# A change to a kernel

A Trainium2 kernel in Tile. Each change is traced through the code before it is run; then its result is given, and at the end why.

## The inputs

From the reference program:

~~~python
D_MODEL = 1024
BATCH = 1
SEQ = 512
DEPTH = 2
GRID_W = 64
CTX_LEN = 256
HEAD_DIM = 64
H_ATT = 6
H_KV = 2
H_RET = 4
H_SSD = 6
SSD_GROUPS = 2
SSD_STATE = 128
SSD_CONV = 5
D_ATT = H_ATT * HEAD_DIM
D_KV = H_KV * HEAD_DIM
D_RET = H_RET * HEAD_DIM
D_SSD = H_SSD * HEAD_DIM
D_XBC = D_SSD + 2 * SSD_GROUPS * SSD_STATE
D_MIX = D_ATT + D_RET + D_SSD
D_FF = 4 * D_MODEL
IN_SPLITS = (D_ATT, D_KV, D_KV, D_RET, D_RET, D_RET, D_RET, D_SSD, D_XBC, 2 * H_SSD)
D_IN = sum(IN_SPLITS)
Q_BLOCK = 128
CHUNK = 128
ROPE_THETA = 10000.0
EPS = 1e-6
F32 = jnp.float32
kernel_name = 'hybrid_parallel_heads_dit_block'
_first_inputs = setup_inputs
_narrow_inputs = setup_inputs
~~~

The reference program's inputs, by name, type and shape:

~~~text
x: float32 [1, 512, 1024]
c: float32 [1, 1024]
ctx: float32 [1, 256, 1024]
c_ctx: float32 [1024]
w_mod: float32 [2, 1024, 6144]
b_mod: float32 [2, 6144]
norm_g: float32 [2, 4, 1024]
w_in: float32 [2, 1024, 2956]
w_out: float32 [2, 1024, 1024]
q_norm_g: float32 [2, 64]
k_norm_g: float32 [2, 64]
ret_decay_logit: float32 [2, 2, 4]
ret_gn_g: float32 [2, 256]
ret_gn_b: float32 [2, 256]
ssd_conv_w: float32 [2, 5, 896]
ssd_conv_b: float32 [2, 896]
ssd_dt_bias: float32 [2, 2, 6]
ssd_a_log: float32 [2, 2, 6]
ssd_d: float32 [2, 6]
ssd_norm_g: float32 [2, 384]
w_ff1: float32 [2, 1024, 4096]
w_ff2: float32 [2, 4096, 1024]
~~~

## The kernel

This version passes the check below. Parts that the changes do not touch are left out, as marked.

~~~python
from contextlib import ExitStack
import numpy as np
import concourse.bass as bass
import concourse.tile as tile
from concourse import mybir
from concourse._compat import with_exitstack
F32 = mybir.dt.float32
F32R = mybir.dt.float32r
F16 = mybir.dt.float16
I32 = mybir.dt.int32
BF16 = mybir.dt.bfloat16
AF = mybir.ActivationFunctionType
ALU = mybir.AluOpType
AX = mybir.AxisListType
PSUM = bass.MemoryType.PSUM
DRAM = bass.MemoryType.DRAM
D = 1024
SEQ = 512
CTX = 256
TOK = SEQ + CTX
DEPTH = 2
KC = D // 128
FF = 4 * D
GRID_W = 64
THETA = 10000.0
EPS = 1e-6
C_ID, C_TU, C_TL, C_COS, C_SIN, C_END = 0, 128, 256, 384, 640, 896
REL = 256
QA, KA, VA, QR, KR, VR, GR, Z0, XBC, DT0 = 0, 384, 512, 640, 896, 1152, 1408, 1664, 2048, 2944
R_B, R_G, R_CW, R_CB, R_SG, R_END = 0, 48, 80, 115, 122, 125
P_QG, P_KG, P_DTB, P_AL, P_RD, P_SD, P_END = 0, 64, 128, 140, 152, 160, 166
# ... lines 32 to 52 left out
def bc(ap, axis, n):
    a = ap.unsqueeze(axis)
    shape = list(a.shape)
    shape[axis] = n
    return a.broadcast_to(shape)
def run(gen, n=99):
    for _ in range(n):
        if next(gen, 0) == 0:
            break
# ... lines 62 to 91 left out
):
    nc = tc.nc
    V, S, G, T = nc.vector, nc.scalar, nc.gpsimd, nc.tensor
    def dump(name, ap):
        if dbg is not None and name in dbg:
            nc.sync.dma_start(dbg[name], ap)
    cp = ctx.enter_context(tc.tile_pool(name="cp", bufs=1))
    sm = ctx.enter_context(tc.tile_pool(name="sm", bufs=2))
    wp = ctx.enter_context(tc.tile_pool(name="wp", bufs=1))
    pp = ctx.enter_context(tc.tile_pool(name="pp", bufs=2, space=PSUM))
    dp = ctx.enter_context(tc.tile_pool(name="dp", bufs=1, space=DRAM))
    def pA(shape, name):
        return pp.tile(shape, F32, tag="pa", name=name)
    def pB(shape, name):
        return pp.tile(shape, F32, tag="pb", name=name)
    def pC(shape, name):
        return pp.tile(shape, F32, tag="pc", name=name)
    ident = cp.tile([128, 128], F32, name="ident")
    nc.sync.dma_start(ident, cst_d[:, C_ID : C_ID + 128])
    sel = cp.tile([128, 4], F32, name="sel")
# ... lines 112 to 115 left out
    for n in (2, 4):
        grp[n] = cp.tile([128, n], F32, name=f"grp{n}")
# ... lines 118 to 120 left out
    epsc = cp.tile([128, 1], F32, name="epsc")
    G.memset(epsc, EPS)
    onehot = cp.tile([128, 12], F32R, name="onehot")
    V.tensor_tensor(onehot, ident[:, 0:12], ident[:, 32:44], ALU.add)
    def transpose(o, i):
        T.transpose(o, i, ident[: i.shape[0], : i.shape[0]])
    def rsqrt(y, xin, n, use):
        h = sm.tile([128, n], F32, tag=f"rh_{use}", name="rq_h", bufs=2 if use in ("x", "qk") else 1)
        t = sm.tile([128, n], F32, tag=f"rt_{use}", name="rq_t", bufs=2 if use in ("x", "qk") else 1)
        i = t.bitcast(I32)
        V.tensor_single_scalar(i, xin.bitcast(I32), 1, ALU.arith_shift_right)
        V.tensor_scalar(y.bitcast(I32), i, -1.0, float(0x5F3759DF), ALU.mult, ALU.add)
        V.tensor_scalar(h, xin, -0.5, None, ALU.mult)
        for _ in range(3):
            if n == 1:
                V.scalar_tensor_tensor(t, y, h, y, ALU.mult, ALU.mult)
            else:
                V.tensor_tensor(t, y, y, ALU.mult)
                V.tensor_tensor(t, t, h, ALU.mult)
            V.scalar_tensor_tensor(y, t, 1.5, y, ALU.add, ALU.mult)
    def rsqrt_mean(y, ssum, use, D=D, n=1):
        h = sm.tile([128, n], F32, tag=f"mh_{use}", name="rm_h", bufs=3 if n == 1 else 1)
        t = sm.tile([128, n], F32, tag=f"mt_{use}", name="rm_t", bufs=3 if n == 1 else 1)
        S.activation(t, ssum, AF.Sqrt, scale=1.0 / D, bias=epsc)
        V.tensor_scalar(h, ssum, -0.5 / D, -0.5 * EPS, ALU.mult, ALU.add)
        V.reciprocal(y, t)
        if n == 1:
            V.scalar_tensor_tensor(t, y, h, y, ALU.mult, ALU.mult)
        else:
            V.tensor_tensor(t, y, y, ALU.mult)
            V.tensor_tensor(t, t, h, ALU.mult)
        V.scalar_tensor_tensor(y, t, 1.5, y, ALU.add, ALU.mult)
    def softplus(y, xin, n):
        e = sm.tile([128, n], F32, tag="sp_e", name="sp_e", bufs=1)
        s = sm.tile([128, n], F32, tag="sp_s", name="sp_s", bufs=1)
        q = sm.tile([128, n], F32, tag="sp_q", name="sp_q", bufs=1)
# ... lines 157 to 168 left out
    def wraw(src, shape, name):
        r = wp.tile([128, 1024], F32, tag="wr", name=f"wr_{name}", bufs=3)
        v = r[:, : shape[1] * shape[2]].rearrange("p (a b) -> p a b", a=shape[1])
        for s_ap, c0, n0 in src:
            nc.sync.dma_start(v[:, :, c0 : c0 + n0], s_ap)
        return v
    def wunit(src, shape, name, lo_eng=None, pool=None):
        h = (pool or wp).tile([128, 2144 if pool is None else 2048], F32R, tag="wh", name=f"wh_{name}", bufs=2 if name[:2] == "o1" and pool else 1 if pool else 3)
        l = (pool or wp).tile([128, 2144 if pool is None else 2048], F32R, tag="wl", name=f"wl_{name}", bufs=2 if name[:2] == "o1" and pool else 1 if pool else 3)
# ... lines 178 to 187 left out
    def wcols(w, k0, cols):
        return lambda a0, an: [(krows(w, k0 + a0, an, c, n), o, n) for c, o, n in cols]
    def krows(w, k0, kn, c0, cn):
        return w[k0 * 128 : (k0 + kn) * 128, c0 : c0 + cn].rearrange("(k p) n -> p k n", p=128)
    crow = sm.tile([R_END, 128], F32, tag="prow", name="crow", bufs=1)[0:16]
# ... lines 193 to 196 left out
    craw = sm.tile([128, 16], F32, tag="craw", name="craw")
    cth = sm.tile([128, 16], F32, tag="cth", name="cth")
    S.activation(craw, cps, AF.Copy, scale=0.5)
    S.activation(cth, craw, AF.Tanh)
    csil = cp.tile([128, KC, 2], F32, name="csil")
    V.scalar_tensor_tensor(csil.rearrange("p k v -> p v k"), cth.rearrange("p (v k) -> p v k", v=2), 1.0,
                           craw.rearrange("p (v k) -> p v k", v=2), ALU.add, ALU.mult)
    chl = cp.tile([128, KC, 4], F32R, name="chl")
    V.tensor_copy(chl[:, :, 0:4:2], csil)
    V.tensor_tensor(chl[:, :, 1:4:2], csil, chl[:, :, 0:4:2].bitcast(F32), ALU.subtract)
    grow = [dp.tile([2, 2, D], F32, name=f"grow{l}") for l in range(DEPTH)]
    pcol = [cp.tile([128, R_END], F32, name=f"pcol{l}") for l in range(DEPTH)]
    abc = [cp.tile([128, 4, KC, 2], F32, name=f"abc{l}") for l in range(DEPTH)]
    def load_pcol(l):
        r = sm.tile([R_END, 128], F32, tag="prow", name=f"prow{l}", bufs=1)
# ... lines 212 to 224 left out
    def mod_cols(l, sec, q, nrow):
# ... lines 226 to 233 left out
        t = sm.tile([128, 2, 4], F32, tag="mc_t", name=f"mc{l}_{sec}")
# ... lines 235 to 239 left out
        else:
            u = sm.tile([128, 4, 4], F32, tag="mc_u", name=f"mu{l}_{sec}")
# ... lines 242 to 251 left out
        else:
# ... lines 253 to 255 left out
            r = sm.tile([R_END, 128], F32, tag="prow", name=f"grow{l}_{sec}", bufs=1)[:8]
# ... lines 257 to 260 left out
    def mod_exact(l, sec, raw, row):
        q = pB([2, 512], f"mq{l}_{sec}")
        for k in range(KC):
            v = raw(f"m{l}_{sec}_{k}")
            nc.sync.dma_start(v, w_mod[l, k * 128 : (k + 1) * 128, sec * 512 : (sec + 1) * 512])
            T.matmul(q, csil[:, k, :], v, start=k == 0, stop=k == KC - 1)
            yield
        r = row([2, 512], f"mr{l}_{sec}")
        S.activation(r, q, AF.Copy)
        mod_cols(l, sec, r, 2)
    def mod_whole(l, sec, row):
        q = pB([2, 512], f"mq{l}_{sec}")
        for u in range(4):
            r = wraw(wcols(w_mod[l], 0, [(sec * 512, 0, 512)])(2 * u, 2), (128, 2, 512), f"m{l}_{sec}_{u}")
            for k in range(2):
                T.matmul(q, csil[:, 2 * u + k, :], r[:, k], start=u + k == 0, stop=u + k == 4)
            if u == 3:
                r = row([2, 512], f"mr{l}_{sec}")
                S.activation(r, q, AF.Copy)
            yield
        mod_cols(l, sec, r, 2)
# ... lines 282 to 318 left out
    def cond_cols(n):
        m = 128 // n
        K = D // m
        r = sm.tile([R_END, 128], F32, tag="prow", name="crow_g", bufs=1)
# ... lines 323 to 327 left out
        a = sm.tile([128, 2 * K], F32, tag=f"cg_a{n}", name="cg_a", bufs=1)
        t = sm.tile([128, 2 * K], F32, tag="cg_t", name="cg_t", bufs=1)
        S.activation(a, q, AF.Copy, scale=0.5)
# ... lines 331 to 333 left out
    def mod_groups(secs, acc, cs):
        n = len(secs)
        m = 128 // n
        for k in range(D // m):
            if k % 2 == 0:
                r2 = wp.tile([128, 1024], F32, tag="wr", name=f"wr_mg{secs[0][0]}_{secs[0][1]}_{k}", bufs=3).rearrange(
# ... lines 340 to 355 left out
        r = sm.tile([128, 2, 4, n], F32, tag="mg_r", name=f"mg{secs[0][0]}_{secs[0][1]}", bufs=1)
# ... lines 357 to 360 left out
    def gate_row(pool, l, which, stream):
        g = pool.tile([128, D], F32, tag="gate", name=f"gr{l}{which}{stream}")
        nc.sync.dma_start(g, grow[l][which, stream].partition_broadcast(128))
        return g
    def norm_stat(src, junk, root=True):
        ss = sm.tile([128, 1], F32, tag="nss", name="nss", bufs=3)
        rs = sm.tile([128, 1], F32, tag="nrs", name="nrs", bufs=3)
        S.activation(junk, src, AF.Square, accum_out=ss)
        if root:
            rsqrt_mean(rs, ss, "n")
            return rs
        V.tensor_scalar(ss, ss, 1.0 / D, EPS, ALU.mult, ALU.add)
        rsqrt(rs, ss, 1, "x")
        return rs
    def modulate(q, xv, tt, l, which, hT, lo_eng=None, ks=(0, KC), cut=KC // 2):
        st = 0 if tt < 4 else 1
        for k in range(*ks):
            A = abc[l][:, 2 * which, k, st : st + 1]
            B = abc[l][:, 2 * which + 1, k, st : st + 1]
# ... lines 380 to 387 left out
    def norm_tile(src, xh, tt, l, which, hT, lo_eng=None, half_bank=None):
        rs = norm_stat(src, xh)
        S.activation(xh, src, AF.Copy, scale=rs)
        if half_bank:
            q = [half_bank([128, 4, 128], f"nps{j}") for j in range(2)]
            q = [q[k // 4][:, k % 4, :] for k in range(KC)]
        else:
            q = pA([128, KC, 128], "nps")
            q = [q[:, k, :] for k in range(KC)]
        for k in range(KC):
            transpose(q[k], xh[:, k * 128 : (k + 1) * 128])
        modulate(q, xh.rearrange("p (k t) -> p k t", k=KC), tt, l, which, hT, lo_eng)
    def mm3(o, a, b, first, last):
        T.matmul(o, a[0], b[0], start=first, stop=False)
        T.matmul(o, a[0], b[1], start=False, stop=False)
        T.matmul(o, a[1], b[0], start=False, stop=last)
    xmid = [dp.tile([TOK, D], F32, name=f"xmid{l}") for l in range(DEPTH)]
    xend = dp.tile([TOK, D], F32, name="xend")
    def rows(ap, tt):
        return ap[tt * 128 : (tt + 1) * 128, :]
    def x_in(l, tt):
        if l == 0:
            return rows(x[0], tt) if tt < 4 else rows(xctx[0], tt - 4)
        return rows(xend, tt)
    def tiles(pool, name, n=6):
        return (pool.tile([128, n, KC, 128], F32R, tag="bigh", name=f"{name}_h"),
                pool.tile([128, n, KC, 128], F32R, tag="bigl", name=f"{name}_l"))
    def big(pool, name, ntok=TOK):
        return (pool.tile([128, KC, ntok], F32R, tag="bigh", name=f"{name}_h"),
                pool.tile([128, KC, ntok], F32R, tag="bigl", name=f"{name}_l"))
    def kv_unit(l):
        return wunit(wcols(w_in[l], 0, [(KA, 0, 256), (DT0, 256, 12)]), (128, 8, 268), f"kv{l}")
    def xbc_unit(l, js, eng=None):
        n = 128 * len(js)
        return wunit(wcols(w_in[l], 0, [(XBC + js[0] * 128, 0, n)]), (128, 8, n), f"xbc{l}{js[0]}", eng)
    def mixers(l, mp, hT, alloc_mix, kvw=None):
        wc = l < DEPTH - 1
        NQ = 6 if wc else 4
        NT = NQ * 128
        t3 = lambda shape, name, dt=F32: mp.tile(shape, dt, tag="t3", name=f"{name}{l}", bufs=4)
        u3 = lambda shape, name, dt=F32: mp.tile(shape, dt, tag="u3", name=f"{name}{l}", bufs=6)
        n9 = lambda shape, name, dt=F32: mp.tile(shape, dt, tag="n9", name=f"{name}{l}", bufs=2)
        m6 = lambda shape, name, dt=F32: mp.tile(shape, dt, tag="m6", name=f"{name}{l}", bufs=3)
        s1 = lambda shape, name, dt=F32: mp.tile(shape, dt, tag="s1", name=f"{name}{l}", bufs=3)
        par = pars[l]
        cst = mp.tile([128, C_END - C_TU], F32, tag="cst", name=f"cst{l}")
# ... lines 434 to 438 left out
        rel = mp.tile([128, REL], F32, tag="rel", name=f"rel{l}")
        nc.sync.dma_start(rel, rel_d)
        qad = dp.tile([TOK, 384], F32, name=f"qad{l}")
        kad = dp.tile([TOK, 128], F32, name=f"kad{l}")
        vad = dp.tile([TOK, 128], F32, name=f"vad{l}")
        qrd = dp.tile([TOK, 256], F32, name=f"qrd{l}")
        krd = dp.tile([TOK, 256], F32, name=f"krd{l}")
        vrd = dp.tile([TOK, 256], F32, name=f"vrd{l}")
        sgd = dp.tile([TOK, 256], F32, name=f"sgd{l}")
        szd = dp.tile([TOK, 384], F32, name=f"szd{l}")
        ssdd = dp.tile([TOK, 384], F32, name=f"ssdd{l}")
        attd = dp.tile([384, TOK], F32, name=f"attd{l}")
        tv = lambda d, n=6: d[0 : n * 128].rearrange("(t p) c -> p t c", p=128)
        v3 = lambda ap: ap.rearrange("p (h d) -> p h d", d=64)
        v4 = lambda ap: ap.rearrange("p (h x d) -> p h x d", x=2, d=32)
        hh, hl = hT
        def tm_group(name, n, cols, nt, consume, banks=(pB,), us=None):
            us = us or [wunit(wcols(w_in[l], 4 * u, cols), (128, 4, n), f"{name}{l}{u}", G if name == "qa" else None) for u in range(2)]
            for tt in range(nt):
                q = banks[tt % len(banks)]([128, 512], f"{name}p{l}{tt}")
                for k in range(KC):
                    u, i = divmod(k, KC // len(us))
                    mm3(q[:, :n], (hh[:, tt, k, :], hl[:, tt, k, :]), (us[u][0][:, i, :], us[u][1][:, i, :]), k == 0, k == KC - 1)
                consume(tt, q)
                yield
        def stage(n, name):
            return mp.tile([128, 512], F32, tag="st", name=f"st_{name}{l}", bufs=3)[:, :n]
        def rope(st, t, nh):
            t2 = s1([128, 384], "rp")[:, : nh * 64]
            sv = sinv[:, t].rearrange("p (x d) -> p x d", x=2)
            G.tensor_tensor(v4(t2)[:, :, :, 0:16], v4(st)[:, :, :, 16:32], bc(sv[:, :, 0:16], 1, nh), ALU.mult)
            G.tensor_tensor(v4(t2)[:, :, :, 16:32], v4(st)[:, :, :, 0:16], bc(sv[:, :, 16:32], 1, nh), ALU.mult)
            G.tensor_tensor(v3(st), v3(st), bc(cosv[:, t], 1, nh), ALU.mult)
            G.tensor_tensor(st, st, t2, ALU.add)
        def qk_norm(q, st, t, nh, goff, ms=None):
            n = nh * 64
            late = ms is not None
            if not late:
                ms = sm.tile([128, 8], F32, tag="qk_m", name="qk_m")[:, :nh]
                rs = sm.tile([128, 8], F32, tag="qk_r", name="qk_r")[:, :nh]
# ... lines 479 to 489 left out
        dtr = cp.tile([128, 6, 12], F32, tag="dtr", name=f"dtr{l}")
        kvr = {}
        kvt = m6([128, 6, 256], "kvt")
        def c_kv(t, q):
            if t % 3 == 0 and l == 0:
                kvr[t // 3] = kvt[:, t : t + 3, :]
            elif t % 3 == 0:
                kvr[t // 3] = wp.tile([128, D], F32, tag="wr", name=f"kvr{l}{t}", bufs=3)[:, 0:768].rearrange(
                    "p (t c) -> p t c", t=3)
            S.activation(kvr[t // 3][:, t % 3, :], q[:, 0:256], AF.Copy)
            V.tensor_tensor(dtr[:, t, :], q[:, 256:268], par[:, P_DTB : P_DTB + 12], ALU.add)
# ... lines 501 to 505 left out
        def kv_post():
            for i in range(2):
# ... lines 508 to 511 left out
                ms = sm.tile([128, 3, 2], F32, tag="km", name=f"km{l}{i}")
                rs = sm.tile([128, 3, 2], F32, tag="kr", name=f"kr{l}{i}")
# ... lines 514 to 524 left out
        def mod_secs(*secs):
            if l == 0:
                for s in secs:
                    yield from (mod_whole if s in (6,7,8,9,) else mod_split)(0, s, lambda shape, name: mp.tile([128, 512], F32, tag="fcol", name=name)[: shape[0]])
        def chain(*gens):
            for g in gens:
                yield from g
        mods_gen = mod_secs(*range(4, 10))
        dtv = mp.tile([128, 6, 12], F32, tag="dtv", name=f"dtv{l}")
        la = mp.tile([128, 6, 12], F32, tag="la", name=f"la{l}")
        fcol = mp.tile([128, 512], F32, tag="fcol", name=f"fcol{l}")[:, :384].rearrange("p (t c) -> p t c", t=6)
        wst = mp.tile([128, 6, 12], F32, tag="wst", name=f"wst{l}")
        dec = mp.tile([128, 6, 12], F32, tag="dec", name=f"dec{l}")
        expf = mp.tile([128, 6, 12], F32, tag="expf", name=f"expf{l}")
        ncol = mp.tile([128, 6, 12], F32, tag="ncol", name=f"ncol{l}")
        frow = u3([128, TOK], "frow", F32R)
        def decays():
            softplus(dtv.rearrange("p a b -> p (a b)"), dtr.rearrange("p a b -> p (a b)"), 72)
            ea = sm.tile([128, 12], F32, tag="ea", name=f"ea{l}")
# ... lines 544 to 567 left out
        BT, CT = {}, {}
# ... lines 569 to 608 left out
        for js in ((3, 4), (5, 6), (0, 1), (2,)):
            h, lo = kvw[1] if js[0] == 3 and len(kvw) > 1 else xbc_unit(l, js)
            for i, j in enumerate(js):
# ... lines 612 to 615 left out
                if j == 5:
                    decays()
        y_tok = n9([128, 6, 384], "y_tok")
        gfb = {}
        def ssd_mask(g):
            q = pA([128, 6, 128], f"G{l}{g}")
            for t in range(NQ):
                T.matmul(q[:, t, :], BT[g][:, tcol(t) : tcol(t) + 128], CT[g][:, tcol(t) : tcol(t) + 128], start=True, stop=True)
            gfb[g] = m6([128, 2, 6, 128], f"gfb{g}")
            V.tensor_tensor(gfb[g][:, 0, :NQ], q[:, :NQ], bc(triu, 1, NQ), ALU.mult)
            V.tensor_tensor(gfb[g][:, 1, :NQ], q[:, :NQ], gfb[g][:, 0, :NQ], ALU.subtract)
        mats = {}
        def ssd_head_a(h):
            g = h // 3
            gf = gfb[g]
            a = t3([128, 6, 128], f"a{h}")
            for d in range(2):
                r = 6 * d + h
                qf = pA([128, 6, 128], f"F{l}{h}{d}")
                qv = qf.rearrange("p a b -> p (a b)")
                oh = onehot[:, r : r + 1].broadcast_to([128, 128])
                T.matmul(qv[:, 0:512], oh, frow[:, 0:512], start=True, stop=True)
                if wc:
                    T.matmul(qv[:, 512:768], oh, frow[:, 512:768], start=True, stop=True)
                for t in range(NQ):
                    if d == 0:
                        S.activation(a[:, t, :], qf[:, t, :], AF.Identity, bias=ncol[:, t, r : r + 1])
                    else:
                        V.scalar_tensor_tensor(a[:, t, :], qf[:, t, :], ncol[:, t, r : r + 1], a[:, t, :], ALU.add, ALU.min)
            S.activation(a[:, :NQ], a[:, :NQ], AF.Exp)
            tb = t3([128, 6, 128], f"tb{h}")
            G.tensor_tensor(tb[:, :NQ], gf[:, 1, :NQ], bc(dtv[:, :NQ, 6 + h], 2, 128), ALU.mult)
            for t in range(NQ):
                V.scalar_tensor_tensor(tb[:, t, :], gf[:, 0, t, :], dtv[:, t, h : h + 1], tb[:, t, :], ALU.mult, ALU.add)
            G.tensor_tensor(tb[:, :NQ], tb[:, :NQ], a[:, :NQ], ALU.mult)
            mats[h] = tb
        def ssd_head_b(h):
            o = 64 * (h % 2)
            xc = slice((h // 2) * 128, (h // 2 + 1) * 128)
            for t0, t1 in ((0, 4), (4, 6))[: 2 if wc else 1]:
                q = pC([128, t1 - t0, 128], f"yi{l}{h}{t0}")
                for t in range(t0, t1):
                    T.matmul(q[:, t - t0, :], mats[h][:, t, :], xs_tok[:, t, xc], start=True, stop=True)
                yv = y_tok[:, t0:t1, h * 64 : (h + 1) * 64]
                V.tensor_tensor(yv, yv, q[:, :, o : o + 64], ALU.add)
        sst = [mp.tile([128, 6, 64], F32, tag=f"S{d}", name=f"S{l}{d}") for d in range(2)]
        orders = ([4, 5, 0, 1, 2, 3], [5, 4, 3, 2, 1, 0])
        def ssd_state(i):
            for d in range(2):
# ... lines 665 to 668 left out
                if i < 5:
                    vw = s1([128, 6, 64], "vw")
                    V.tensor_tensor(vw, v3(xs_tok[:, t]), bc(wst[:, t, hs], 2, 64), ALU.mult)
                if i > 0 and (wc or t < 4):
                    q = pC([128, 6, 64], f"in{l}{d}{i}")
                    for g in range(2):
                        T.matmul(f2(q[:, 3 * g : 3 * g + 3, :]), CT[g][:, tcol(t) : tcol(t) + 128],
                                 f2(st[:, 3 * g : 3 * g + 3, :]), start=True, stop=True)
                    yv = v3(y_tok[:, t])
                    for h in range(6):
                        V.scalar_tensor_tensor(yv[:, h, :], q[:, h, :], expf[:, t, 6 * d + h : 6 * d + h + 1], yv[:, h, :],
                                               ALU.mult, ALU.add)
                if i < 5:
                    q = pC([128, 6, 64], f"ds{l}{d}{i}")
                    for g in range(2):
                        T.matmul(f2(q[:, 3 * g : 3 * g + 3, :]), b_tok[:, t, g * 128 : (g + 1) * 128],
# ... lines 685 to 691 left out
        qss = mp.tile([128, 6, 6], F32, tag="qss", name=f"qss{l}")
        qrs = mp.tile([128, 6, 6], F32, tag="qrs", name=f"qrs{l}")
        G.memset(qss, 1.0)
        def c_qa(t, q):
            st = stage(384, f"qa{t}")
            qk_norm(q[:, 0:384], st, t, 6, P_QG, qss[:, t, :])
            nc.sync.dma_start(tv(qad)[:, t, :], st)
        def c_krv(t, q):
            st = stage(512, f"krv{t}")
            S.activation(st, q, AF.Copy)
            if t < 4:
                rope(st[:, 0:256], t, 4)
            nc.sync.dma_start(tv(krd)[:, t, :], st[:, 0:256])
            nc.sync.dma_start(tv(vrd)[:, t, :], st[:, 256:512])
        def c_qg(t, q):
            st = stage(512, f"qg{t}")
            th = s1([128, 384], f"th{t}")[:, 0:256]
            S.activation(st[:, 0:256], q[:, 0:256], AF.Copy)
            S.activation(th, q[:, 256:512], AF.Tanh, scale=0.5)
            S.activation(st[:, 256:512], q[:, 256:512], AF.Copy, scale=0.5)
            V.scalar_tensor_tensor(st[:, 256:512], th, 1.0, st[:, 256:512], ALU.add, ALU.mult)
            nc.sync.dma_start(tv(sgd)[:, t, :], st[:, 256:512])
            if t < 4:
                rope(st[:, 0:256], t, 4)
            nc.sync.dma_start(tv(qrd)[:, t, :], st[:, 0:256])
        def c_z(t, q):
            st = stage(384, f"zt{t}")
            hz = s1([128, 384], f"zh{t}")
            S.activation(st, q[:, 0:384], AF.Tanh, scale=0.5)
            S.activation(hz, q[:, 0:384], AF.Copy, scale=0.5)
            V.scalar_tensor_tensor(st, st, 1.0, hz, ALU.add, ALU.mult)
            nc.sync.dma_start(tv(szd)[:, t, :], st)
        fill = chain(tm_group("qa", 384, [(QA, 0, 384)], NQ, c_qa), tm_group("z", 384, [(Z0, 0, 384)], NQ, c_z))
        ssd_mask(0)
        ssd_head_a(0)
        ssd_mask(1)
        nf = [1, 1, 1, 1, 1, 1, 1, 1, 1, 1, 1, 1] if wc else [1, 1, 1, 1, 1, 1, 1, 1, 1, 1, 1, 1]
        for h in range(6):
            run(fill, nf[2 * h])
            if h < 5:
                ssd_head_a(h + 1)
            run(fill, nf[2 * h + 1])
            ssd_state(h)
            if h == 0:
                for t in range(NQ):
                    (G, V)[t % 2].tensor_tensor(v3(y_tok[:, t]), v3(xs_tok[:, t]), bc(par[:, P_SD : P_SD + 6], 2, 64), ALU.mult)
            ssd_head_b(h)
        run(fill)
        ssq = sm.tile([128, 6], F32, tag="ssq", name=f"ssq{l}")
        rq = sm.tile([128, 6], F32, tag="rqs", name=f"rqs{l}")
        G.memset(ssq, 1.0)
        for t in range(NQ):
            sz = s1([128, 384], f"sz{t}")
            nc.sync.dma_start(sz, tv(szd)[:, t, :])
            yv = y_tok[:, t, :]
            G.tensor_tensor(yv, yv, sz, ALU.mult)
            S.activation(sz, yv, AF.Square, accum_out=ssq[:, t : t + 1])
        V.tensor_scalar(ssq, ssq, 1.0 / 384, EPS, ALU.mult, ALU.add)
        rsqrt(rq, ssq, 6, "ssd")
        for t in range(NQ):
            S.activation(y_tok[:, t, :], y_tok[:, t, :], AF.Copy, scale=rq[:, t : t + 1])
        nc.sync.dma_start(tv(ssdd, NQ), y_tok[:, :NQ, :])
        def dup_T(d, h, nt, nm):
            dd = t3([128, 6, 2, 64], f"dd{nm}")
            for j in range(2):
                nc.sync.dma_start(dd[:, :nt, j, :], tv(d, nt)[:, :, h * 64 : (h + 1) * 64])
            q = pA([128, TOK], f"dT{nm}{l}")
            for t in range(nt):
                transpose(q[:, t * 128 : (t + 1) * 128], dd[:, t].rearrange("p a b -> p (a b)"))
            return q[:, : nt * 128]
        def stack_k(d, h, nm):
            q = dup_T(d, h, 6, f"k{nm}")
            k1 = u3([128, TOK], f"k1{nm}", F32R)
            S.activation(k1, q, AF.Copy, scale=0.125)
            V.scalar_tensor_tensor(k1[64:128], q[64:128], 0.125, k1[64:128].bitcast(F32), ALU.mult, ALU.subtract)
            return k1
        def split_q(d, h, nm):
            q = dup_T(d, h, NQ, f"q{nm}")
            qh = u3([128, TOK], f"qh{nm}", F32R)
            ql = u3([128, TOK], f"ql{nm}", F32R)
            S.activation(qh[:, :NT], q, AF.Copy)
            V.tensor_tensor(ql[:, :NT], q, qh[:, :NT].bitcast(F32), ALU.subtract)
            return qh, ql
        vraw = t3([128, 6, 128], "vraw")
        nc.sync.dma_start(vraw, tv(vad))
        vat = n9([128, 6, 2, 128], "vat", F32R)
        vr4 = vraw.rearrange("p t (h d) -> p t h d", d=64)
# ... lines 779 to 781 left out
        qsv = qss.rearrange("p a b -> p (a b)")
        V.tensor_scalar(qsv, qsv, 1.0 / 64, EPS, ALU.mult, ALU.add)
        rsqrt(qrs.rearrange("p a b -> p (a b)"), qsv, 36, "qa")
        def att_prep(h):
            if h % 3 == 0:
                ak[h // 3] = stack_k(kad, h // 3, f"a{h // 3}")
            aq[h] = split_q(qad, h, f"a{h}")
        def att_head(h):
            hk = h // 3
            k1 = ak[hk]
            qh, ql = aq[h]
            den = sm.tile([128, 6], F32, tag="den", name=f"den{l}{h}")
            mx = sm.tile([128, 6], F32, tag="mx", name=f"mx{l}{h}")
            odd = h % 2
            main, other = (slice(64, 128), slice(0, 64)) if odd else (slice(0, 64), slice(64, 128))
            for tp in range(NQ // 2):
                k0, nk = (0, 6) if tp < 2 else (4, 2)
                PT = [m6([128, 2, 3, 256], f"PT{h}{tp}{i}", F32R) for i in range(2 if nk == 6 else 1)]
                for t in (2 * tp, 2 * tp + 1):
                    qc = slice(t * 128, (t + 1) * 128)
                    q = pA([128, nk * 128], f"s{l}{h}{t}")
                    for b0 in range(0, nk * 128, 512):
                        b1 = min(b0 + 512, nk * 128)
                        kk = k1[:, k0 * 128 + b0 : k0 * 128 + b1]
                        T.matmul(q[:, b0:b1], qh[:, qc], kk, start=True, stop=False)
                        T.matmul(q[:, b0:b1], ql[:, qc], kk, start=False, stop=True)
                    V.tensor_reduce(mx[:, t : t + 1], q, AX.X, ALU.max, negate=True)
                    p = t3([128, nk, 128], f"P{h}{t}")
                    pf = p.rearrange("p a b -> p (a b)")
                    V.tensor_tensor(mx[:, t : t + 1], mx[:, t : t + 1], qrs[:, t, h : h + 1], ALU.mult)
                    S.activation(pf, q, AF.Exp, bias=mx[:, t : t + 1], scale=qrs[:, t, h : h + 1], accum_out=den[:, t : t + 1])
                    V.reciprocal(den[:, t : t + 1], den[:, t : t + 1])
                    if t % 2:
                        S.activation(pf, pf, AF.Copy, scale=den[:, t : t + 1])
                    else:
                        V.tensor_scalar(pf, pf, den[:, t : t + 1], None, ALU.mult)
                    dc = slice((t % 2) * 128, (t % 2 + 1) * 128)
                    for i in range(len(PT)):
                        n = min(nk, 3)
                        q2 = pC([128, n, 128], f"pt{l}{h}{t}{i}")
                        for kt in range(n):
                            transpose(q2[:, kt, :], p[:, 3 * i + kt, :])
                        S.activation(PT[i][:, 0, :n, dc], q2, AF.Copy)
                        V.tensor_tensor(PT[i][:, 1, :n, dc], q2, PT[i][:, 0, :n, dc].bitcast(F32), ALU.subtract)
                o = pC([128, 256], f"pv{l}{h}{tp}")
                for kt in range(nk):
                    for j in range(2):
                        T.matmul(o, vat[:, k0 + kt, hk, :], PT[kt // 3][:, j, kt % 3, :], start=kt == 0 and j == 0,
                                 stop=kt == nk - 1 and j == 1)
                f = s1([128, 256], f"fo{h}{tp}")[main]
                S.activation(f, o[other], AF.Copy)
                V.tensor_tensor(f, f, o[main], ALU.add)
                nc.sync.dma_start(attd[h * 64 : (h + 1) * 64, tp * 256 : (tp + 1) * 256], f)
                yield
        lg = sm.tile([128, 8], F32, tag="lg", name=f"lg{l}")
        ng = sm.tile([128, 8], F32, tag="ng", name=f"ng{l}")
        nlg = sm.tile([128, 8], F32, tag="nlg", name=f"nlg{l}")
        lgc = sm.tile([128, 4], F32, tag="lgc", name=f"lgc{l}", bufs=1)
        g128 = sm.tile([128, 4], F32, tag="g128", name=f"g128{l}", bufs=1)
        kwt = sm.tile([128, 4, 2], F32, tag="kwt", name=f"kwt{l}", bufs=1)
# ... lines 842 to 845 left out
        V.tensor_copy(lgc[64:128], lg[64:128, 4:8])
        S.activation(g128, lgc, AF.Exp, scale=128.0)
        V.tensor_scalar(kwt[:, :, 0], lg[:, 0:4], rel[:, 127:128], None, ALU.mult)
        V.tensor_scalar(kwt[:, :, 1], nlg[:, 4:8], rel[:, 0:1], None, ALU.mult)
# ... lines 850 to 852 left out
        def ret_decay(h):
            W = n9([128, 2304], f"W{h}")
            V.tensor_scalar(W[:, 256:384], rel[:, 0:128], nlg[:, 4 + h : 5 + h], None, ALU.mult)
            V.scalar_tensor_tensor(W[:, 0:128], rel[:, 0:128], lg[:, h : h + 1], W[:, 256:384], ALU.mult, ALU.min)
            S.activation(W[:, 0:128], W[:, 0:128], AF.Exp)
            S.activation(W[:, 128:256], rel[:, 128:256], AF.Exp, scale=lgc[:, h : h + 1])
            rw[h] = W
        def ret_prep(h):
            W = rw[h]
            dup = [t3([128, 6, 2, 64], f"dd{i}r{h}") for i in "kq"]
            for dd, d, nt in ((dup[0], krd, 6), (dup[1], qrd, NQ)):
                for j in range(2):
                    nc.sync.dma_start(dd[:, :nt, j, :], tv(d, nt)[:, :, h * 64 : (h + 1) * 64])
            kw = W[:, 1152:1920].rearrange("p (t x d) -> p t x d", t=6, x=2)
            G.tensor_tensor(kw, dup[0], bc(bc(kwt[:, h], 1, 6), 3, 64), ALU.mult)
# ... lines 868 to 874 left out
            q2 = u3([128, TOK], f"q2{h}")
            S.activation(kT[:, :NT], ps[0][0:64, :NT], AF.Copy, scale=0.125)
            S.activation(qT[:, :NT], ps[1][0:64, :NT], AF.Copy)
            t128 = lambda ap: ap[:, :NT].rearrange("p (t c) -> p t c", c=128)
# ... lines 879 to 881 left out
        def ret_head(h):
            kT, kw = rk[h]
            qT, q2 = rqq[h]
            W = rw[h]
# ... lines 886 to 889 left out
            R = W[:, 384:1152].rearrange("p (t c) -> p t c", t=6)
            for t0, t1 in ((0, 4), (4, 6))[: 2 if wc else 1]:
                q = pC([128, t1 - t0, 128], f"rs{l}{h}{t0}")
                for t in range(t0, t1):
                    ts = slice(t * 128, (t + 1) * 128)
                    T.matmul(q[:, t - t0], kT[:, ts], qT[:, ts], start=True, stop=True)
                V.tensor_tensor(R[:, t0:t1], q, bc(W[:, 0:128], 1, t1 - t0), ALU.mult)
            ds = pC([128, 6, 64], f"rd{l}{h}")
            for t in range(6):
                T.matmul(ds[:, t], kw[:, t].rearrange("p a b -> p (a b)"), v[:, t], start=True, stop=True)
            yield
            st = mp.tile([128, 6, 64], F32, tag=f"S{h % 2}", name=f"rst{l}{h}")
# ... lines 902 to 911 left out
            yield
            y = pB([128, 6, 64], f"ry{l}{h}")
            for t in range(NQ):
                T.matmul(y[:, t], R[:, t], v[:, t], start=True, stop=False)
# ... lines 916 to 919 left out
            var = sm.tile([128, 6], F32, tag="var", name=f"var{l}{h}")[:, :NQ]
            rs = sm.tile([128, 6], F32, tag="grs", name=f"grs{l}{h}")[:, :NQ]
            S.activation(sq, y[:, :NQ], AF.Square)
            V.tensor_reduce(var, sq, AX.X, ALU.add)
            if True and h == 3:
                rsqrt_mean(rs, var, "gn", 64, NQ)
            else:
                V.tensor_scalar(var, var, 1.0 / 64, EPS, ALU.mult, ALU.add)
                rsqrt(rs, var, NQ, "gn")
            d = ry[pr][:, :NQ, h % 2, :]
            V.tensor_tensor(d, y[:, :NQ], bc(rs, 2, 64), ALU.mult)
# ... lines 931 to 934 left out
        def ret_gain(h):
            hs = slice(h * 64, (h + 1) * 64)
            gb = s1([128, 2, 64], f"gb{h}")
            for i, ap in enumerate((ret_gn_g[l], ret_gn_b[l])):
                nc.sync.dma_start(gb[:, i], ap[hs].partition_broadcast(128))
            a, b = (ryt[h % 2][:, c : c + 384].rearrange("p (t d) -> p t d", d=64)[:, :NQ] for c in (768, 1152))
            nc.sync.dma_start(a, tv(sgd, NQ)[:, :, hs])
            G.tensor_tensor(b, a, bc(gb[:, 1], 1, NQ), ALU.mult)
            G.tensor_tensor(a, a, bc(gb[:, 0], 1, NQ), ALU.mult)
            gs[h] = (a, b)
        def centre_v(h):
            v = vrr[:, :, h * 64 : (h + 1) * 64]
            mu = sm.tile([128, 6], F32, tag="mu", name=f"mu{l}{h}")
            V.tensor_reduce(mu, v, AX.X, ALU.add)
            V.tensor_scalar(mu, mu, 1.0 / 64, None, ALU.mult)
            V.tensor_tensor(v, v, bc(mu, 2, 64), ALU.subtract)
        def put(kc, q, scale=None, lo_eng=None):
            hi = mh[:, kc, :NT]
            S.activation(hi, q, AF.Copy, scale=1.0 if scale is None else scale)
            if scale is None:
                (lo_eng or V).tensor_tensor(ml[:, kc, :NT], q, hi.bitcast(F32), ALU.subtract)
            else:
                V.scalar_tensor_tensor(ml[:, kc, :NT], q, scale, hi.bitcast(F32), ALU.mult, ALU.subtract)
        def put_tok(kc, f):
            q = pA([128, TOK], f"sT{l}{kc}")
            for t in range(NQ):
                transpose(q[:, t * 128 : (t + 1) * 128], f[:, t, :])
            put(kc, q[:, :NT], None if kc < 5 else pcol[l][:, R_SG + kc - 5 : R_SG + kc - 4])
        def put_ssd(j):
            f = t3([128, 6, 128], f"fr{j}")
            nc.sync.dma_start(f[:, :NQ], tv(ssdd, NQ)[:, :, j * 128 : (j + 1) * 128])
            put_tok(5 + j, f)
        def put_att(j):
            f = t3([128, TOK], f"fa{j}")
            nc.sync.dma_start(f[:, :NT], attd[j * 128 : (j + 1) * 128, :NT])
            put(j, f[:, :NT], None, G)
        fill = chain(tm_group("krv", 512, [(KR, 0, 512)], 6, c_krv, (pB, pC)),
                     tm_group("qg", 512, [(QR, 0, 256), (GR, 256, 256)], NQ, c_qg), mods_gen)
        att_prep(0)
        for h in range(6):
            if h < 5:
                att_prep(h + 1)
            else:
                ret_decay(0)
            for _ in att_head(h):
                run(fill, 1)
        mixT = alloc_mix()
        mh, ml = mixT
        vrr = m6([128, 6, 256], "vrr")
        nc.sync.dma_start(vrr, tv(vrd))
        ret_prep(0)
        centre_v(0)
# ... lines 987 to 990 left out
        for h in range(4):
            if h == (3, 2)[l] and l in (0,1,):
                wpre = wout_units(l, (0,))
            if h == (3, 3)[l] and wpre:
                wo = wout_begin(l, mixT, wpre, 6)
            if h < 3:
                ret_decay(h + 1)
                ret_prep(h + 1)
                centre_v(h + 1)
            for i, _ in enumerate(ret_head(h)):
                run(fill, 5)
                if i == 1:
                    ret_gain(h)
                if i in (0,2) and puts:
                    puts.pop(0)()
                run(wo, 2)
        run(fill)
        run(wo)
        return mixT, wpre
    WO_ORDER = [5, 6, 7, 0, 1, 2, 3, 4]
    def wout_unit(l, half, u, pool=None):
        return wunit(wcols(w_out[l], 4 * u, [(half * 512, 0, 512)]), (128, 4, 512), f"o{l}{half}{u}", None, pool)
    def wout_units(l, halves):
        us = {(half, u): wout_unit(l, half, u) for half in halves for u in ((1, 0) if half == 0 else (1,))}
        return us, [None, None], [0, 0]
    def wout_part(mixT, us, q, half, k, cols, first, last):
        mh, ml = mixT
        h, lo = us[half, k // 4]
        mm3(q, (mh[:, k, cols], ml[:, k, cols]), (h[:, k % 4, :], lo[:, k % 4, :]), first, last)
    def wout_begin(l, mixT, pre, n):
        us, q, done = pre
        for i in range(n):
            half, j = divmod(i, 6)
            if i == 0:
                t = pA([128, 2, 512], f"op{l}0")
                q[:] = [t[:, 0], t[:, 1]]
            wout_part(mixT, us, q[half], half, WO_ORDER[j], slice(0, 128), j == 0, False)
            done[half] = j + 1
            yield
    def wout_phase(l, cpool, mixT, h2T):
        NQ = 6 if l < DEPTH - 1 else 4
        mixT, wpre = mixT
        us, q0, done = wpre or ({}, [None, None], [0, 0])
        for half in range(2):
            for u in (1, 0):
                if (half, u) not in us:
                    us[half, u] = wout_unit(l, half, u, cpool if half == 1 and (u == 0 or l == 1) else None)
        for tt in range(NQ):
            cols = slice(tt * 128, (tt + 1) * 128)
# ... lines 1040 to 1043 left out
            for half in range(2):
                d = done[half] if tt == 0 else 0
                q.append(q0[half] if tt == 0 and q0[0] is not None else (pB, pC)[tt % 2]([128, 512], f"op{l}{half}{tt}"))
                for i in range(d, KC):
                    wout_part(mixT, us, q[half], half, WO_ORDER[i], cols, i == 0, i == KC - 1)
            last = tt == NQ - 1
            if last:
                pre = ff_begin(l, h2T)
            sandwich(cpool, q, g1, x_in(l, tt), rows(xmid[l], tt), tt, l, 1, h2T, V, 2, pC if last else None)
        for i in range(2, len(pre[1])):
            ff1_part(pre[1][i], h2T, pre[0][i // 2], i % 2, 0, 256)
        return pre
    def sandwich(pool, o, gate, xsrc, xdst, tt, nl, nwhich, hT, eng, bufs=2, half_bank=None, geng=None):
        xt = pool.tile([128, D], F32, tag="xt", name="xt", bufs=bufs)
        t = pool.tile([128, D], F32, tag="tt", name="tt", bufs=bufs)
        nc.sync.dma_start(xt, xsrc)
        geng = geng or V
        junk = pool.tile([128, 512], F32, tag="junk", name="junk", bufs=2)
        ss = sm.tile([128, 2], F32, tag="oss", name="oss", bufs=3)
        rs = sm.tile([128, 1], F32, tag="ors", name="ors", bufs=3)
        hv = (slice(0, 512), slice(512, 1024))
        for j in range(2):
            S.activation(junk, o[j], AF.Square, accum_out=ss[:, j : j + 1])
        for j in range(2):
            geng.tensor_tensor(t[:, hv[j]], o[j], gate[:, hv[j]], ALU.mult)
        V.tensor_tensor(ss[:, 0:1], ss[:, 0:1], ss[:, 1:2], ALU.add)
        rsqrt_mean(rs, ss[:, 0:1], "o")
        for cs in hv if hT is None and tt == SEQ // 128 - 1 else (slice(0, D),):
            V.scalar_tensor_tensor(xt[:, cs], t[:, cs], rs, xt[:, cs], ALU.mult, ALU.add)
            nc.sync.dma_start(xdst[:, cs], xt[:, cs])
        if hT is not None:
            norm_tile(xt, t, tt, nl, nwhich, hT, eng, half_bank)
    def load_w1(l, b, v, eng=None):
        return wunit(wcols(w_ff1[l], 0, [(b * 512 + v * 256, 0, 256)]), (128, 8, 256), f"f{l}{b}{v}", eng)
    def ff1_part(q, h2T, w, fc, t0, t1):
        hh, hl = h2T
        wh, wl = w
        fs = slice(fc * 128, (fc + 1) * 128)
        ts = slice(t0 // 128, t1 // 128)
        qv = q[:, t0:t1].rearrange("p (t c) -> p t c", c=128)
        for k in range(KC):
            mm3(qv, (wh[:, k, fs], wl[:, k, fs]), (hh[:, ts, k, :], hl[:, ts, k, :]), k == 0, k == KC - 1)
# ... lines 1086 to 1098 left out
    def ff_phase(l, fp, h2T, pre, alloc_next):
        wc = l < DEPTH - 1
        NQ = 6 if wc else 4
        NT = NQ * 128
        kvw = []
        acc = [fp.tile([128, D], F32, tag="acc", name=f"acc{l}{t}", bufs=NQ) for t in range(NQ)]
        NB = FF // 512
        w1, qpre = pre
        secs = [[(0, 10), (0, 11)]] + [[(1, s + i) for i in range(4)] for s in range(0, 12, 4)] if wc else []
        ga = lambda m, s: fp.tile([128, 2, 512], F32, tag="ga", name=f"ga{m}_{s}", bufs=2)
        cs = {n: cond_cols(n) for n in (2, 4)} if wc else None
        mods_gen = (y for s in secs for y in mod_groups(s, ga(*s[0]), cs[len(s)]))
        for b in range(NB):
# ... lines 1112 to 1114 left out
            for v in range(2):
                w = (w1[v] if v < len(w1) else load_w1(l, 0, 1)) if b == 0 else w1 if v == 0 else load_w1(l, b, 1)
                for fc in range(2):
# ... lines 1118 to 1125 left out
                    uh = fp.tile([128, NT], F32R, tag="uh", name=f"uh{l}", bufs=4)
                    ul = fp.tile([128, NT], F32R, tag="ul", name=f"ul{l}", bufs=4)
                    r = fp.tile([128, D], F32, tag="xt", name=f"r{l}", bufs=3)[:, :NT]
# ... lines 1129 to 1138 left out
            def ff2(tt, fpart):
                cols = slice(tt * 128, (tt + 1) * 128)
                if tt not in qs:
                    qs[tt] = [P([128, 512], f"f2{l}{b}{tt}{half}") for half, P in enumerate((pB, pC))]
                for half in range(2):
                    ns = slice(half * 512, (half + 1) * 512)
                    for f in fpart:
                        mm3(qs[tt][half], (uu[f][0][:, cols], uu[f][1][:, cols]),
                            (w2[f // 2][0][:, f % 2, ns], w2[f // 2][1][:, f % 2, ns]), f == 0, f == 3)
# ... lines 1148 to 1176 left out
    def load_par(l):
        pars[l] = cp.tile([128, P_END], F32, tag="par", name=f"par{l}")
        for o, n, ap in (
            (P_QG, 64, q_norm_g[l]),
            (P_KG, 64, k_norm_g[l]),
            (P_DTB, 12, dt_bias[l].rearrange("a b -> (a b)")),
            (P_AL, 12, a_log[l].rearrange("a b -> (a b)")),
            (P_RD, 8, ret_decay[l].rearrange("a b -> (a b)")),
            (P_SD, 6, ssd_d[l]),
        ):
            nc.sync.dma_start(pars[l][:, o : o + n], ap.partition_broadcast(128))
    def start(mp, hT):
        raws = [lambda name, tag=tag, n=n: mp.tile([128, 776], F32, tag=tag, name=name, bufs=n)[:, :512]
                for tag, n in (("u3", 6), ("t3", 4))]
        acc = mp.tile([128, 1536], F32, tag="m6", name="acc_m", bufs=3)[:, :1024].rearrange("p (s n) -> p s n", s=2)
        def weave(a, b):
            for _ in a:
                next(b, None)
                yield
            yield from b
        row = lambda shape, name: mp.tile([128, 512], F32, tag="fcol", name=name)[: shape[0]]
        def gens():
            yield from mod_exact(0, 0, raws[0], row)
            yield from weave(mod_exact(0, 2, raws[0], row), mod_sums(0, 1, acc, raws[1]))
            yield from mod_exact(0, 3, raws[1], row)
        gemv = gens()
        kvw = []
        big9 = [mp.tile([128, 2304], F32, tag="n9", name=f"x9{i}", bufs=2) for i in range(2)]
        big6 = [mp.tile([128, 1536], F32, tag="m6", name=f"x6{i}", bufs=3) for i in range(2)]
        xT = [b[:, o : o + D] for b, o in ((big9[0], 0), (big9[0], D), (big9[1], 0), (big9[1], D), (big6[0], 0), (big6[1], 0))]
        ss = sm.tile([128, 6], F32, tag="xss", name="xss", bufs=1)
        rs = sm.tile([128, 6], F32, tag="xrs", name="xrs", bufs=1)
# ... lines 1209 to 1238 left out
    L = ExitStack()
    pa = L.enter_context(tc.tile_pool(name="pa", bufs=1))
    hT = tiles(pa, "h0")
    with tc.tile_pool(name="m0", bufs=1, side="right") as mp:
# ... lines 1243 to 1245 left out
    R = ExitStack()
    pr = R.enter_context(tc.tile_pool(name="pr", bufs=1, side="right"))
    h2T = tiles(pr, "h20")
    with tc.tile_pool(name="c0", bufs=1) as cpool:
# ... lines 1250 to 1253 left out
    with tc.tile_pool(name="f0", bufs=1) as fp:
        hT, kvw = ff_phase(0, fp, h2T, pre, lambda: tiles(pr, "h1"))
    dump("h1", hT[0].bitcast(F32))
    with tc.tile_pool(name="m1", bufs=1) as mp:
        mixT = mixers(1, mp, hT, lambda: big(pr, "mix1", SEQ), kvw)
    dump("mix1", mixT[0][0].bitcast(F32))
    L = ExitStack()
    pa = L.enter_context(tc.tile_pool(name="pa1", bufs=1))
    h2T = tiles(pa, "h21", 4)
    with tc.tile_pool(name="c1", bufs=1) as cpool:
        pre = wout_phase(1, cpool, mixT, h2T)
    R.close()
    with tc.tile_pool(name="f1", bufs=1, side="right") as fp:
        ff_phase(1, fp, h2T, pre, None)
    L.close()
_INS = ["x", "c", "ctx", "c_ctx", "w_mod", "b_mod", "norm_g", "w_in", "w_out", "q_norm_g", "k_norm_g",
        "ret_decay_logit", "ret_gn_g", "ret_gn_b", "ssd_conv_w", "ssd_conv_b", "ssd_dt_bias", "ssd_a_log",
        "ssd_d", "ssd_norm_g", "w_ff1", "w_ff2"]
def kernel(**inputs):
# ... lines 1273 to 1279 left out
    aps = [nc.dram_tensor(n, a.shape, mybir.dt.from_np(a.dtype), kind="ExternalInput").ap() for n, a in arrays.items()]
    o = nc.dram_tensor("out_0_dram", (1, SEQ, D), F32, kind="ExternalOutput").ap()
# ... lines 1282 to 1286 left out
~~~

## The check

Each version is built for the chip and then run in the instruction-level simulator with its race detector on. The run must end, and the outputs must be finite and agree with the reference within bounds. A version can fail by a data race, a semaphore race, a deadlock, NaN or inf, wrong values, a read of memory that it has not written, or a refusal by the build. The simulator fills memory that was never written with NaN and refuses most reads of bytes that still belong to an earlier tile. Tile gives a tile its slot at its first write; tiles of one tag take their slots in the order in which the code first writes them, while other ready work may be reordered; a deadlock over slots is found when the kernel is built.

## Change 1, to the kernel above

~~~diff
--- before.py
+++ after.py
@@ -721,7 +721,9 @@
             S.activation(hz, q[:, 0:384], AF.Copy, scale=0.5)
             V.scalar_tensor_tensor(st, st, 1.0, hz, ALU.add, ALU.mult)
             nc.sync.dma_start(tv(szd)[:, t, :], st)
-        fill = chain(tm_group("qa", 384, [(QA, 0, 384)], NQ, c_qa), tm_group("z", 384, [(Z0, 0, 384)], NQ, c_z))
+        krv = tm_group("krv", 512, [(KR, 0, 512)], 6, c_krv)
+        z = tm_group("z", 384, [(Z0, 0, 384)], NQ, c_z)
+        fill = chain(tm_group("qa", 384, [(QA, 0, 384)], NQ, c_qa), z if l == 0 else (next(krv) for _ in range(1)))
         ssd_mask(0)
         ssd_head_a(0)
         ssd_mask(1)
@@ -737,20 +739,23 @@
                     (G, V)[t % 2].tensor_tensor(v3(y_tok[:, t]), v3(xs_tok[:, t]), bc(par[:, P_SD : P_SD + 6], 2, 64), ALU.mult)
             ssd_head_b(h)
         run(fill)
-        ssq = sm.tile([128, 6], F32, tag="ssq", name=f"ssq{l}")
-        rq = sm.tile([128, 6], F32, tag="rqs", name=f"rqs{l}")
-        G.memset(ssq, 1.0)
-        for t in range(NQ):
-            sz = s1([128, 384], f"sz{t}")
-            nc.sync.dma_start(sz, tv(szd)[:, t, :])
-            yv = y_tok[:, t, :]
-            G.tensor_tensor(yv, yv, sz, ALU.mult)
-            S.activation(sz, yv, AF.Square, accum_out=ssq[:, t : t + 1])
-        V.tensor_scalar(ssq, ssq, 1.0 / 384, EPS, ALU.mult, ALU.add)
-        rsqrt(rq, ssq, 6, "ssd")
-        for t in range(NQ):
-            S.activation(y_tok[:, t, :], y_tok[:, t, :], AF.Copy, scale=rq[:, t : t + 1])
-        nc.sync.dma_start(tv(ssdd, NQ), y_tok[:, :NQ, :])
+        def ssd_gate():
+            ssq = sm.tile([128, 6], F32, tag="ssq", name=f"ssq{l}")
+            rq = sm.tile([128, 6], F32, tag="rqs", name=f"rqs{l}")
+            G.memset(ssq, 1.0)
+            for t in range(NQ):
+                sz = s1([128, 384], f"sz{t}")
+                nc.sync.dma_start(sz, tv(szd)[:, t, :])
+                yv = y_tok[:, t, :]
+                G.tensor_tensor(yv, yv, sz, ALU.mult)
+                S.activation(sz, yv, AF.Square, accum_out=ssq[:, t : t + 1])
+            V.tensor_scalar(ssq, ssq, 1.0 / 384, EPS, ALU.mult, ALU.add)
+            rsqrt(rq, ssq, 6, "ssd")
+            for t in range(NQ):
+                S.activation(y_tok[:, t, :], y_tok[:, t, :], AF.Copy, scale=rq[:, t : t + 1])
+            nc.sync.dma_start(tv(ssdd, NQ), y_tok[:, :NQ, :])
+        if l == 0:
+            ssd_gate()
         def dup_T(d, h, nt, nm):
             dd = t3([128, 6, 2, 64], f"dd{nm}")
             for j in range(2):
@@ -968,16 +973,18 @@
             f = t3([128, TOK], f"fa{j}")
             nc.sync.dma_start(f[:, :NT], attd[j * 128 : (j + 1) * 128, :NT])
             put(j, f[:, :NT], None, G)
-        fill = chain(tm_group("krv", 512, [(KR, 0, 512)], 6, c_krv, (pB, pC)),
-                     tm_group("qg", 512, [(QR, 0, 256), (GR, 256, 256)], NQ, c_qg), mods_gen)
+        qg = tm_group("qg", 512, [(QR, 0, 256), (GR, 256, 256)], NQ, c_qg)
+        fill = chain(krv, qg, mods_gen) if l == 0 else chain(z, krv, qg)
         att_prep(0)
         for h in range(6):
             if h < 5:
                 att_prep(h + 1)
             else:
                 ret_decay(0)
-            for _ in att_head(h):
+            for i, _ in enumerate(att_head(h)):
                 run(fill, 1)
+                if l and h * 2 + i == 5:
+                    ssd_gate()
         mixT = alloc_mix()
         mh, ml = mixT
         vrr = m6([128, 6, 256], "vrr")
~~~

### Trace

1. The diff, hunk by hunk.
- Hunk 1: `krv` is created early with the default `banks=(pB,)` instead of `(pB, pC)`. `z` becomes a named generator. The first `fill` is qa then z for l=0, and qa then one step of `krv` for l=1. Tags touched: `wh`/`wl` (bufs=3 in `wp`), `pb`, `st`, `s1`, DRAM `krd`, `vrd`, `szd`.
- Hunk 2: the gating block becomes `ssd_gate()`, called in the old place only for l=0. It touches `y_tok` (tag `n9`, bufs=2), `sz` (`s1`), `ssq`, `rq`, `szd`, `ssdd`.
- Hunk 3: the second `fill` is `chain(krv, qg, mods_gen)` for l=0 and `chain(z, krv, qg)` for l=1. `ssd_gate()` is called for l=1 when `h * 2 + i == 5`.

2. Layer 0. The first fill has qa (6 steps) and z (6 steps), as before, and `ssd_gate()` is traced at the old point. A generator body does not run at creation, so the `wunit` calls of `krv` still run at its first `next`, in the attention loop. The one difference is that krv's accumulators all come from `pb`. Each `q` is written by the `mm3` chain and released after `S.activation(st, q, AF.Copy)` in `c_krv` before the next is requested, so the two `pb` slots rotate. Layer 0 closes on that line.

3. Layer 1, first fill, NQ=4. The loop calls `run(fill, 1)` twelve times. Calls 1 to 4 are qa tiles 0 to 3. Call 5 ends qa and pulls from `(next(krv) for _ in range(1))`, which runs krv's tt=0 and yields None. `None == 0` is false, so `run` does not break early. Calls 6 to 12 get the default 0 and break. krv is left suspended after tile 0, with five tiles to go.

4. Weight slots held by the suspended krv. `us = us or [wunit(...) for u in range(2)]` makes two units, each with one `wh` and one `wl` tile. With `pool is None` the tag has bufs=3. Writing order for `wh` in layer 1: qa0, qa1, krv0, krv1. The qa units are last read at qa tile 3, before krv starts. krv0 takes the third slot and krv1 takes the slot freed by qa0. After call 5 two of three slots are held by krv0 and krv1, whose last readers are the `mm3` calls of tt=5: `(us[u][0][:, i, :], us[u][1][:, i, :])` with `u, i = divmod(k, 4)`, so both units are read at every tile. The body of `wunit` is left out; the two `tile` lines with their tag and bufs are printed.

5. Layer 1, second fill, `chain(z, krv, qg)`. `att_head` yields `NQ // 2` = 2 times per head, 12 steps in all. Steps by (h, i): (0,0) z0, (0,1) z1, (1,0) z2, (1,1) z3, (2,0) krv1, (2,1) krv2, (3,0) krv3, (3,1) krv4, (4,0) krv5, (4,1) qg0, (5,0) qg1, (5,1) qg2. Does z get its weights? At (0,0) `tm_group("z", ...)` asks for two units. Unit z-u0 takes the third slot, freed by qa1. Unit z-u1 needs a fourth live `wh` tile: krv0, krv1 and z-u0 occupy all three. z-u0 is released only after z tile 3, and z tile 0 at k=4 already reads z-u1. So z-u1 can only take a krv slot, which frees after krv tile 5.

6. Can krv tiles 1 to 5 be scheduled ahead of z, since other ready work may be reordered? Each needs a PSUM tile: `q = banks[tt % len(banks)]([128, 512], ...)`, tag `pb`, for both z and krv. Tiles of one tag are first written in code order. The code order in `pb` is z0, z1, z2, z3, krv1, ..., krv5, with 2 slots. z0's accumulator is first written at k=0 with z-u0, and z1's likewise can start, k=0 to 3. Both then stall at k=4 for z-u1 and cannot be released, since `c_z` reads them only after the chain ends. z2's accumulator has no slot, and krv1's comes after z2's and z3's in the order. The cycle: z-u1 waits for a `wh` slot, which waits for krv tile 5's matmuls, which wait for a `pb` slot ordered behind z2, which waits for z0 to finish, which waits for z-u1. The tag `st` (bufs=3) repeats the constraint: `stage(512, "krv1")` is written after z's four stage tiles, and those are written from finished z accumulators. No printed line releases a krv unit earlier. This is a slot deadlock on every schedule.

7. The tag `n9`, bufs=2, in layer 1. `y_tok = n9(...)` is now live until `ssd_gate()` at h=2, i=1. `vat = n9(...)` takes the second slot and is read through head 5. `W = n9([128, 2304], ...)` in `ret_decay(0)` comes at h=5, after the gate's final `dma_start(tv(ssdd, NQ), y_tok...)`, so it takes y_tok's slot. Before the change W0 also lived beside `vat`, so at most two are live. Tiles made in the left-out lines 569 to 608 are not visible; on the printed lines this point holds.

8. Who writes `szd` before the gate reads it? `c_z` for t=0 to 3 is traced at steps (0,0) to (1,1), and the gate runs after step (2,1), where 2·2+1=5. No other pair gives 5, as i is 0 or 1. All four row blocks `tv(szd)[:, t, :]` are written in code order before `dma_start(sz, ...)`, and `szd` is a pool tile whose accesses Tile tracks. No unwritten read arises there.

9. `sz` shares tag `s1` (bufs=3) with `f` in `att_head`, `t2` in `rope` and `hz`. The gate is called after the yield, when `f` has had its last read traced, and each `sz` ends at its `Square`. These lifetimes are short and sequential.

10. Readers after attention in layer 1. `vrr` loads `vrd` after krv5 at step (4,0), which is in order. `ret_prep(0)` loads `tv(qrd, 4)` after step 12, when qg0 to qg2 only have been traced; qg3 comes with `run(fill, 5)` in the first `ret_head` step. Before the change the count was 6 krv + 4 qg = 10 steps, within 12. Now it is 4 + 5 + 4 = 13. So rows 384 to 511 of `qrd` are read in code order before `c_qg(3)` writes them, a second fault that would show as an unwritten read or NaN at run time.

11. Weighing. Two faults stand, both in layer 1. The cycle of steps 5 and 6 over `wh`/`wl` and `pb` is certain on every schedule, and a deadlock over slots is found when the kernel is built. The early read of `qrd` in step 10 would need a run, and lies later in the program as well. The forecast is a deadlock reported at build, at z's second weight unit.

Verdict before the run: it deadlocks (chance of passing: 2 in 100).

### Result

The version deadlocked.

~~~text
DeadlockException: Deadlock detected!
Tile wh_z11_11301 (needed by I-11305, InstActivation from kernel.py::185) is waiting for a slot of tag 'wh' of pool 'wp' (bufs=3); all of that tag's slots are held by wh_krv10_10847, wh_krv11_10857, wh_z10_11291.
Tile zp12_11517 (needed by I-11518, InstMatmult from kernel.py::401) is waiting for a slot of tag 'pb' of pool 'pp' (bufs=2); all of that tag's slots are held by zp10_11311, zp11_11407.
Tile W01_12350 (needed by I-12354, InstActivation from kernel.py::863) is waiting for a slot of tag 'n9' of pool 'm1' (bufs=2); all of that tag's slots are held by vat1_11128, y_tok1_10544.
Tile wr_qg10_2_12295 (needed by I-12296, InstDMACopy from kernel.py::173) is waiting for a slot of tag 'wr' of pool 'wp' (bufs=3); all of that tag's slots are held by wr_qg10_0_12290, wr_z11_0_11303, wr_z11_2_11307.
Tile pt1120_11561 (needed by I-11562, InstMatmult from kernel.py::126) is waiting for a slot of tag 'pc' of pool 'pp' (bufs=2); all of that tag's slots are held by pv101_11390, pv110_11500.
Tile P221_11778 (needed by I-11780, InstActivation from kernel.py::817) is waiting for a slot of tag 't3' of pool 'm1' (bufs=4); all of that tag's slots are held by P121_11556, P131_11579, P201_11679, P211_11702.
If the tiles on a line above must be live at the same time, raise bufs= for their tag or give some of them another tag.
  line 1289, in kernel: with tile.TileContext(nc) as tc:
~~~

## Trying a fix

Steps 4 to 6 found this: wh_z11_11301 waits while wh_krv10_10847, wh_krv11_10857 and wh_z10_11291 fill 'wh', and zp12_11517 waits behind zp10_11311 and zp11_11407. This repair finishes krv before z, moves the gate after z3, and recovers step 10's missing qg step.

~~~diff
--- before.py
+++ after.py
@@ -724,5 +724,5 @@
         krv = tm_group("krv", 512, [(KR, 0, 512)], 6, c_krv)
         z = tm_group("z", 384, [(Z0, 0, 384)], NQ, c_z)
-        fill = chain(tm_group("qa", 384, [(QA, 0, 384)], NQ, c_qa), z if l == 0 else (next(krv) for _ in range(1)))
+        fill = chain(tm_group("qa", 384, [(QA, 0, 384)], NQ, c_qa), z if l == 0 else (next(krv) for _ in range(2)))
         ssd_mask(0)
         ssd_head_a(0)
@@ -975,5 +975,5 @@
             put(j, f[:, :NT], None, G)
         qg = tm_group("qg", 512, [(QR, 0, 256), (GR, 256, 256)], NQ, c_qg)
-        fill = chain(krv, qg, mods_gen) if l == 0 else chain(z, krv, qg)
+        fill = chain(krv, qg, mods_gen) if l == 0 else chain(krv, z, qg)
         att_prep(0)
         for h in range(6):
@@ -984,5 +984,5 @@
             for i, _ in enumerate(att_head(h)):
                 run(fill, 1)
-                if l and h * 2 + i == 5:
+                if l and h * 2 + i == 7:
                     ssd_gate()
         mixT = alloc_mix()
~~~

Two early krv steps leave 4 krv, 4 z and 4 qg, exactly the 12 attention steps. The krv units are dead before z1 needs a slot, z3 lands at index 7, and the gate follows it. y_tok then ends before W0 needs 'n9', and qrd is complete before ret_prep(0). The remaining risk is an unseen lifetime in left-out lines; it weighs little, since the message shows only vat1 and y_tok1 in 'n9'. Chance of passing: 91 in 100.

The patched version passed the check.

The run confirms that the three edits together cure the slot deadlock for the check; it was not run on a chip. It tested no edit alone, so it does not prove that step 10's early read of `qrd` would have failed. The patch gives up z ahead of krv's remaining tiles and traces `ssd_gate()` two attention steps later. A fourth `wh` and `wl` buffer is another place to mend the deadlock, if space allows; it was not run, and alone it would leave the 13 steps of step 10.

## Why change 1 failed

The deciding rule is the check's statement on Tile: tiles of one tag are first written in code order, and, as the message shows, a tag has only `bufs` slots. When all of those slots are held by tiles whose release depends on work ordered behind the waiting tile, none of them ever frees its slot.

In the original kernel each `tm_group` was traced to its end before the next opened its units, so no suspended group held weights across another.

On a chip. The build stops while the instructions are being ordered, so no program exists and nothing reaches a chip.

The trace in hindsight. Steps 5 and 6 decided it, and they hold: the message names the same `wh` holders, the same waiting z unit, and z's first two accumulators holding `pb`.

Step 4 rested on the left-out body of `wunit`, and its order "qa0, qa1, krv0, krv1" omits the earlier kv and xbc units; the message confirms the holders regardless. Step 7 rested partly on left-out lines. `W01_12350` does wait on `n9`, likely because the gate needs z's output; the patched version still holds `y_tok` into the attention phase and passes, so `n9` is no separate fault. Step 10's count of 13 against 12 holds. Its outcome was not run, and the patched version, with 4 + 4 + 4 = 12 steps, does not have it.

To carry over. When a change suspends a generator partway and starts another on the same pool tags, count the tiles still live in each tag against `bufs`, and check whether the work that frees them is ordered behind the new tiles in a shared tag. Recount the fill steps against the first reader of each result.
